# A change to a kernel

A Trainium2 kernel in raw Bass. Each change is traced through the code before it is run; then its result is given, and at the end why.

## The inputs

From the reference program:

~~~python
D_MODEL = 1024
BATCH = 1
SEQ = 256
DEPTH = 2
MEM_LEN = 256
ATTN_HEADS = 8
ATTN_WIDTH = D_MODEL // 2
ATTN_HEAD_DIM = ATTN_WIDTH // ATTN_HEADS
POOL_GROUPS = 4
POOL_WIDTH = D_MODEL // 4
POOL_GROUP_DIM = POOL_WIDTH // POOL_GROUPS
POOL_WINDOWS = (2, 4, 8, 16)
CONV_GROUPS = 4
CONV_WIDTH = D_MODEL // 4
CONV_K = 3
MIX_WIDTH = ATTN_WIDTH + POOL_WIDTH + CONV_WIDTH
IN_SPLIT_WIDTHS = (ATTN_WIDTH, ATTN_WIDTH, ATTN_WIDTH, POOL_WIDTH, CONV_WIDTH, CONV_WIDTH, CONV_WIDTH)
IN_PROJ_WIDTH = sum(IN_SPLIT_WIDTHS)
DILATED_BRANCHES = ((128, 1), (512, 4), (2048, 16))
MAX_WINDOW = 2048
Q_BLOCK = 128
NEG_INF = -1e30
REL_BUCKETS = 32
REL_MAX_DIST = 128
XATTN_HEADS = 4
XATTN_HEAD_DIM = 128
XATTN_WIDTH = XATTN_HEADS * XATTN_HEAD_DIM
D_FF_DENSE = 2816
N_EXPERTS = 8
TOP_K = 2
D_FF_EXPERT = 3584
N_DENSE = (DEPTH + 1) // 2
N_MOE = DEPTH // 2
EPS = 1e-6
kernel_name = "hybrid_dilated_pool_conv_moe_trunk"
_drawn_inputs = setup_inputs
def setup_inputs(seed: int = 0) -> dict:
    key = jax.random.key(seed)
    ks = jax.random.split(key, 24)
    f32 = jnp.float32
    def w(k, shape, fan_in):
        return jax.random.normal(k, shape, f32) * (fan_in ** -0.5)
    def gain(k, shape):
        return 1.0 + 0.02 * jax.random.normal(k, shape, f32)
    return {
        "x": jax.random.normal(ks[0], (BATCH, SEQ, D_MODEL), f32),
        "mem": jax.random.normal(ks[1], (BATCH, MEM_LEN, D_MODEL), f32),
        "rel_bias": 0.5 * jax.random.normal(ks[2], (REL_BUCKETS, ATTN_HEADS), f32),
        "mem_norm_g": gain(ks[3], (D_MODEL,)),
        "mix_norm_g": gain(ks[4], (DEPTH, D_MODEL)),
        "w_in": w(ks[5], (DEPTH, D_MODEL, IN_PROJ_WIDTH), D_MODEL),
        "conv_w": w(ks[6], (DEPTH, CONV_K, CONV_WIDTH), CONV_K),
        "pool_w": w(ks[7], (DEPTH, POOL_GROUPS, POOL_GROUP_DIM, POOL_GROUP_DIM), POOL_GROUP_DIM),
        "pool_scale": gain(ks[8], (DEPTH, POOL_WIDTH)) + 0.1 * jax.random.normal(ks[9], (DEPTH, POOL_WIDTH), f32),
        "w_out": w(ks[10], (DEPTH, MIX_WIDTH, D_MODEL), MIX_WIDTH),
        "xattn_norm_g": gain(ks[11], (DEPTH, D_MODEL)),
        "wq_x": w(ks[12], (DEPTH, D_MODEL, XATTN_WIDTH), D_MODEL),
        "wkv_x": w(ks[13], (DEPTH, D_MODEL, 2 * XATTN_WIDTH), D_MODEL),
        "wo_x": w(ks[14], (DEPTH, XATTN_WIDTH, D_MODEL), XATTN_WIDTH),
        "ffn_norm_g": gain(ks[15], (DEPTH, D_MODEL)),
        "w13_dense": w(ks[16], (N_DENSE, D_MODEL, 2 * D_FF_DENSE), D_MODEL),
        "w2_dense": w(ks[17], (N_DENSE, D_FF_DENSE, D_MODEL), D_FF_DENSE),
        "router_w": w(ks[18], (N_MOE, D_MODEL, N_EXPERTS), D_MODEL),
        "w13_moe": w(ks[19], (N_MOE, N_EXPERTS, D_MODEL, 2 * D_FF_EXPERT), D_MODEL),
        "w2_moe": w(ks[20], (N_MOE, N_EXPERTS, D_FF_EXPERT, D_MODEL), D_FF_EXPERT),
        "final_norm_g": gain(ks[21], (D_MODEL,)),
    }
def setup_inputs(seed=0):
    import zlib
    import numpy as np
    out = dict(_drawn_inputs(seed))
    spreads = {}
    factors = {'mem_norm_g': 4.799, 'xattn_norm_g': 8.0, 'final_norm_g': 7.555, 'ffn_norm_g': 3.043}
    for name, (base, spread) in spreads.items():
        noise = np.random.default_rng([zlib.crc32(name.encode()), seed]).standard_normal(out[name].shape)
        drawn = base * np.exp(spread * noise) if base else spread * noise
        out[name] = __import__('jax').numpy.asarray(drawn.astype(out[name].dtype))
    for name, factor in factors.items():
        out[name] = (out[name] * factor).astype(out[name].dtype)
    return out
~~~

## The kernel

This version passes the check below. Parts that the changes do not touch are left out, as marked.

~~~python
from contextlib import ExitStack
import numpy as np
import concourse.bass as bass
from concourse import mybir
F32, F32R, I32, BF16 = mybir.dt.float32, mybir.dt.float32r, mybir.dt.int32, mybir.dt.bfloat16
ACT = mybir.ActivationFunctionType
ALU = mybir.AluOpType
AX = mybir.AxisListType
P = 128
D = 1024
KD = D // P
T = 256
NT = T // P
DEPTH = 2
EPS = 1e-6
HEADS, DH = 8, 64
# ... lines 17 to 24 left out
FE = 3584
NE = 8
OVER = 3
ITEMS = NE + OVER
FT = 512
UNIT = 2048
RAW = 6
SPLIT = 3
LAYER_UNITS = 24
DENSE_UNITS = 36
ITEM_UNITS = 6 * (FE // FT)
DENSE_STEPS = FD // FT
DENSE_TURNS = DENSE_STEPS + 1
# ... lines 38 to 44 stand in the diff
    d = np.maximum(dist, 1).astype(np.float32)
    large = exact + (np.log(d / exact) / np.log(MAX_DIST / exact) * (BUCKETS - exact)).astype(np.int32)
    large = np.minimum(large, BUCKETS - 1)
    return np.where(dist < exact, dist, large).astype(np.int32)
def shape_constants():
    table = np.zeros((BUCKETS + 1, SKEW_W), np.float32)
    for i in range(SKEW_W):
        dist = T - 1 - i
# ... lines 53 to 66 left out
    less8 = np.tile(np.arange(NE, dtype=np.float32) - NE, (P, NT, 1))
# ... lines 68 to 105 left out
class Chain:
    def __init__(self, eng, sem):
        self.eng, self.sem, self.base, self.n = eng, sem, 0, 0
    def step(self, ins):
        ins.then_inc(self.sem, 1)
        self.n += 1
        return ins
    def wait(self):
        self.eng.wait_ge(self.sem, self.base + self.n)
    def link(self, ins):
        self.step(ins)
        self.wait()
    def restart(self, base):
        self.base, self.n = base, 0
class Stream:
    def __init__(self, first, rounds):
        self.halves, self.rounds = first * 2, rounds
    def upto(self, u, half=1):
        return self.halves + (2 * u + half + 1)
    def landed(self, u):
        return (self.rounds + (u // RAW + 1)) * 16
# ... lines 127 to 129 left out
def _build(nc, io, ctx):
    def sb(name, shape, dt=F32):
        return ctx.enter_context(nc.sbuf_tensor(name, shape, dt))
    sems = {}
    def sem(name):
        if name not in sems:
            sems[name] = ctx.enter_context(nc.semaphore(name))
        return sems[name]
# ... lines 138 to 141 left out
    xn = sb("xn", [P, NT, D])
# ... lines 143 to 149 left out
    bias = sb("bias", [P, HEADS, T])
    qk = sb("qk", [P, 2, PAIRS, T])
    v = sb("v", [P, NT, 512])
    prob = sb("prob", [P, 2, 512])
    probT = sb("probT", [P, 2, 512])
# ... lines 155 to 177 left out
    less8 = sb("less8", [P, NT, NE])
    lg = sb("lg", [P, NT, NE])
    tmp8 = sb("tmp8", [P, NT, NE])
# ... lines 181 to 200 stand in the diff
    iota = mats[:, 3, :]
    xn_flat = xn[:, :, :].rearrange("p t d -> p (t d)")
    qk_flat = qk[:, :, :, :].rearrange("p a b t -> p (a b t)")
    mem_sb = bias[:, :, :].rearrange("p h c -> p (h c)").rearrange("p (t d) -> p t d", t=NT)
    table = probT[0:BUCKETS + 1, 0, 0:SKEW_W]
    skew_rows = prob[0:HEADS, 0, 0:SKEW_W]
    conv_c = xn_flat[:, 0:512].rearrange("p (b t) -> p b t", b=2)
    conv_y = xn_flat[:, 512:1024].rearrange("p (b t) -> p b t", b=2)
    pooled = xn_flat[:, 1024:1536].rearrange("p (b t) -> p b t", b=2)
    y_tok = xn_flat[:, 0:1024].rearrange("p (t f) -> p t f", t=NT)
    hid = qk_flat[:, 0:1024].rearrange("p (t f) -> p t f", t=NT)
# ... lines 212 to 220 stand in the diff
    def hold(eng, name, count):
        eng.wait_ge(sem(name), count)
        eng.sem_inc(sem("held"), 1)
    @block.sync
    def _(sp):
        def load(st, u, src, width=UNIT):
            hold(sp, "raw_free", st.upto(u))
            sp.dma_start(raw[:, u % RAW, 0:width], src).then_inc(sem(f"raw{u % RAW}"), 16)
        sp.dma_start(x[:, :, :], io["x"][0].rearrange("(t p) d -> p t d", p=P)).then_inc(sem("x_in"), 16)
        sp.dma_start(g_row[:, :], io["mix_norm_g"][0].rearrange("(o d) -> o d", o=1).broadcast_to([P, D]))\
            .then_inc(sem("first_gain_in"), 16)
        sp.dma_start(mats[:, :, :], io["mats"]).then_inc(sem("mats_in"), 16)
# ... lines 233 to 258 left out
        sp.wait_ge(sem("info_ready"), 1)
        n_items = sp.value_load(info[0:1, 0:1], min_val=NE, max_val=ITEMS)
# ... lines 261 to 268 left out
        for t in range(NT):
            sp.wait_ge(sem("xn_ready"), 2 * (3 * DEPTH + 1) + t + 1)
            sp.dma_start(io["out"][0, t * P:(t + 1) * P, :], xn[:, t, :]).then_inc(sem("out_done"), 16)
        sp.wait_ge(sem("out_done"), 16 * NT)
    @block.gpsimd
    def _(pool):
# ... lines 275 to 280 left out
        pool.dma_start(rel[0:BUCKETS, :], io["rel_bias"]).then_inc(sem("table_in"), 16)
        pool.dma_start(table, io["bias_table"]).then_inc(sem("table_in"), 16)
        pool.wait_ge(sem("x_in"), 16)
        pool.dma_start(mem_sb, io["mem"][0].rearrange("(t p) d -> p t d", p=P)).then_inc(sem("mem_in"), 16)
        load_gain(1, io["mem_norm_g"])
        pool.dma_start(pool_inv[:, :, :], io["pool_inv"]).then_inc(sem("params_in"), 16)
        pool.wait_ge(sem("skew_rows"), 1)
        pool.dma_start(skew.ap(), skew_rows.unsqueeze(1).broadcast_to([HEADS, P, SKEW_W])).then_inc(sem("skew_out"), 16)
        for l in range(DEPTH):
# ... lines 290 to 295 left out
            pool.dma_start(pool_s[:, :], io["pool_scale"][l].rearrange("(b p) -> p b", p=P), allow_slow_non_contiguous=True)\
                .then_inc(sem("params_in"), 16)
            load_gain(l * 3 + 2, io["xattn_norm_g"][l])
            if l == 0:
                pool.wait_ge(sem("skew_out"), 16)
                pool.dma_start(bias[:, :, :], bass.AP(skew, P - 1, [[SKEW_W - 1, P], [P * SKEW_W, HEADS], [1, T]]))\
                    .then_inc(sem("bias_in"), 16)
                pool.dma_start(router[:, :, :], io["router_w"][0].rearrange("(k p) e -> p k e", p=P))\
# ... lines 304 to 310 stand in the diff
            act.wait_ge(sem(f"raw{u % RAW}"), st.landed(u))
            n = width // 2
            for half in range(2):
                act.wait_ge(sem("unit_used"), st.upto(u, half))
                act.activation(w_hi[:, u % SPLIT, half, 0:n], raw[:, u % RAW, half * n:(half + 1) * n], ACT.Copy)\
                    .then_inc(sem("unit_hi"), 1)
        def norm(m, src):
            act.activation(xn[:, 1, :], src[:, 1, :], ACT.Square, accum_out=ss[:, 1:2])\
# ... lines 319 to 331 left out
        def silu_tiles(width, tiles, g_bank):
            for t in range(tiles):
                act.activation(hid[:, t, 0:width], bank[g_bank + t][:, 0:width], ACT.Silu)\
                    .then_inc(sem("silu"), 1)
        def hidT_hi(width, tiles, g_bank):
            for t in range(tiles):
                n = width // P
                act.activation(yT_hi[:, 0:n, t * P:(t + 1) * P], banks4(g_bank + t)[:, 0:n, :], ACT.Copy)\
                    .then_inc(sem("hidT_hi"), 1)
# ... lines 341 to 345 left out
        with act.Fori(0, DEPTH) as l:
# ... lines 347 to 419 left out
            for t in range(NT):
                act.wait_ge(sem("xyT_mm"), l * 2 + t + 1)
                act.activation(yT_hi[:, 0:4, t * P:(t + 1) * P], banks4(4 + t), ACT.Copy).then_inc(sem("xyT_hi"), 1)
# ... lines 423 to 427 left out
            with act.If(l < 1):
# ... lines 429 to 434 left out
                with act.Fori(1, DENSE_STEPS) as j:
                    sj = Stream(LAYER_UNITS + (j - 1) * 6, LAYER_UNITS // RAW + (j - 1))
                    hi(sj, 4)
                    hi(sj, 5)
                    act.wait_ge(sem("hidT_mm"), j)
# ... lines 440 to 447 left out
                act.wait_ge(sem("hidT_mm"), DENSE_STEPS)
# ... lines 449 to 455 left out
                hi(st, e + 6, 1024)
                act.wait_ge(sem("hidT_mm"), DENSE_STEPS + 1)
                hidT_hi(FT // 2, NT, 2)
                hi(st, e + 7, 1024)
                act.preload_act_table_set("natural_log_exp_and_others")
                act.wait_ge(sem("x_ready"), 4)
                norm(4, x)
                turned_hi(4, (0, 1, 2, 3), xT_hi)
# ... lines 464 to 469 stand in the diff
        def gathered_hi(i):
            for b in range(2):
                act.wait_ge(sem("gather_mm"), i * 2 + b + 1)
# ... lines 473 to 514 stand in the diff
        c = Chain(dve, sem("dve_step"))
        def lo(st, u, width=UNIT):
            n = width // 2
            for half in range(2):
                dve.wait_ge(sem("unit_hi"), st.upto(u, half))
                dve.tensor_tensor(w_lo[:, u % SPLIT, half, 0:n], raw[:, u % RAW, half * n:(half + 1) * n],
                                  w_hi[:, u % SPLIT, half, 0:n].bitcast(F32), ALU.subtract)\
                    .then_inc(sem("raw_free"), 1)
        def rest(out, src, hi_part):
            return dve.tensor_tensor(out, src, hi_part.bitcast(F32), ALU.subtract)
        def norm(m, src):
# ... lines 526 to 529 left out
            dve.tensor_scalar(nw[:, 0, :], ss[:, :], 1.0 / D, EPS, ALU.mult, ALU.add).then_inc(sem("newton"), 1)
            dve.wait_ge(sem("rstd_guess"), m + 1)
            dve.tensor_tensor(nw[:, 1, :], r0[:, :], r0[:, :], ALU.mult).then_inc(sem("newton"), 1)
            dve.wait_ge(sem("newton"), m * 5 + 2)
            dve.tensor_tensor(nw[:, 2, :], nw[:, 0, :], nw[:, 1, :], ALU.mult).then_inc(sem("newton"), 1)
            dve.wait_ge(sem("newton"), m * 5 + 3)
            dve.tensor_scalar(nw[:, 1, :], nw[:, 2, :], -0.5, 1.5, ALU.mult, ALU.add).then_inc(sem("newton"), 1)
            dve.wait_ge(sem("newton"), m * 5 + 4)
            dve.tensor_tensor(rstd[:, :], r0[:, :], nw[:, 1, :], ALU.mult).then_inc(sem("newton"), 1)
# ... lines 539 to 543 left out
            for t in range(NT):
                dve.scalar_tensor_tensor(xn[:, t, :], src[:, t, :], rstd[:, t:t + 1], g_row[:, :],
                                         ALU.mult, ALU.mult).then_inc(sem("xn_ready"), 1)
        def turned_lo(m, banks, dst_hi, dst_lo):
            for i in range(4):
# ... lines 549 to 551 left out
                rest(dst_lo[s], banks4(banks[i]), dst_hi[s]).then_inc(sem("xT_lo"), 1)
        def add_to_x(st, units, banks):
            for col in range(2):
                used(dve, st, units[col])
                for t in range(NT):
                    s = slice(col * 512, (col + 1) * 512)
                    last = dve.tensor_tensor(x[:, t, s], x[:, t, s], bank[banks[2 * col + t]][:, :], ALU.add)
            last.then_inc(sem("x_ready"), 1)
        def gate_tiles(width, tiles, silus):
            for t in range(tiles):
                dve.wait_ge(sem("silu"), silus + (t + 1))
                dve.tensor_tensor(hid[:, t, 0:width], hid[:, t, 0:width], bank[t][:, 0:width], ALU.mult)\
                    .then_inc(sem("hid_ready"), 1)
        def hidT_lo(width, tiles, g_bank, his):
            n = width // P
            for t in range(tiles):
                dve.wait_ge(sem("hidT_hi"), his + (t + 1))
                s = (slice(None), slice(0, n), slice(t * P, (t + 1) * P))
                rest(yT_lo[s], banks4(g_bank + t)[:, 0:n, :], yT_hi[s]).then_inc(sem("hidT_lo"), 1)
        dve.sem_inc(sem("raw_free"), 2 * RAW)
        dve.memset(eps_col[:, :], EPS).then_inc(sem("consts"), 1)
        dve.memset(zeros[:, :], 0.0).then_inc(sem("zeros"), 1)
# ... lines 574 to 580 stand in the diff
        dve.wait_ge(sem("skew_mm"), 1)
        dve.tensor_copy(skew_rows, bank[7][0:HEADS, 0:SKEW_W]).then_inc(sem("skew_rows"), 1)
        dve.sem_inc(sem("x_ready"), 1)
        head = c.n
        with dve.Fori(0, DEPTH) as l:
            l1 = l + 1
            c.restart(l * DVE_LAYER + head)
            st = Stream(l * (LAYER_UNITS + DENSE_UNITS), l * ((LAYER_UNITS + DENSE_UNITS) // RAW))
# ... lines 589 to 604 left out
            def back(buf, k):
                return buf[:, :, 16 - k:16 - k + T]
            dve.wait_ge(sem("bias_in"), 16)
            for i in range(HEADS + 1):
                if i < HEADS:
# ... lines 610 to 617 left out
                    c.wait()
                    dve.tensor_scalar(nmx[:, h % 2, :], mx[:, h % 2, :], -1.0, None, ALU.mult)\
                        .then_inc(sem("logits"), 1)
                if i >= 1:
# ... lines 622 to 625 left out
                    dve.tensor_copy(probT[:, h % 2, 0:3 * P], bank[h % 2][:, 0:3 * P]).then_inc(sem("probT_sb"), 1)
# ... lines 627 to 692 left out
            for i in range(XHEADS + 1):
# ... lines 694 to 702 left out
                if i >= 1:
# ... lines 704 to 707 left out
                    dve.tensor_copy(probT[:, h % 2, :], bank[h % 2][:, :]).then_inc(sem("xprobT_sb"), 1)
# ... lines 709 to 717 left out
            for t in range(NT):
                dve.wait_ge(sem("xyT_hi"), l * 2 + t + 1)
                s = (slice(None), slice(0, 4), slice(t * P, (t + 1) * P))
                rest(yT_lo[s], banks4(4 + t), yT_hi[s]).then_inc(sem("xyT_lo"), 1)
# ... lines 722 to 726 left out
            with dve.If(l < 1):
# ... lines 728 to 731 left out
                with dve.Fori(1, DENSE_STEPS) as j:
                    sj = Stream(LAYER_UNITS + (j - 1) * 6, LAYER_UNITS // RAW + (j - 1))
# ... lines 734 to 750 left out
                lo(st, e + 7, 1024)
# ... lines 752 to 755 left out
            dve.nop()
        assert c.n == DVE_LAYER, c.n
        c.restart(head + DEPTH * DVE_LAYER)
# ... lines 759 to 764 stand in the diff
        dve.tensor_copy(parts_sb, bank[0][0:2 * NE, 0:T]).then_inc(sem("parts_sb"), 1)
        dve.wait_ge(sem("parts_mm"), 1)
        parts = bank[2][:, 0:NT * 2 * NE].rearrange("p (t a e) -> p t a e", t=NT, a=2)
        c.link(dve.tensor_copy(lg_lo[:, :, :], parts[:, :, 1, :]))
        c.link(dve.tensor_tensor(lg[:, :, :], lg_lo[:, :, :], parts[:, :, 0, :], ALU.add))
        def pick_first(best, place, out):
            c.link(dve.tensor_reduce(best, lg[:, :, :], AX.X, ALU.max))
            c.link(dve.tensor_tensor(tmp8[:, :, :], lg[:, :, :], over_experts(best), ALU.is_equal))
            c.link(dve.tensor_tensor(tmp8[:, :, :], tmp8[:, :, :], less8[:, :, :], ALU.mult))
            c.link(dve.tensor_reduce(place, tmp8[:, :, :], AX.X, ALU.min))
            c.link(dve.tensor_tensor(out, less8[:, :, :], over_experts(place), ALU.is_equal))
        pick_first(top[:, 0, :], top[:, 3, :], sel1[:, :, :])
        c.link(dve.scalar_tensor_tensor(lg[:, :, :], sel1[:, :, :], -3e38, lg[:, :, :], ALU.mult, ALU.add))
        pick_first(top[:, 4, :], top[:, 5, :], sel2[:, :, :])
        dve.tensor_tensor(top[:, 1, :], top[:, 4, :], top[:, 0, :], ALU.subtract).then_inc(sem("top_diff"), 1)
        dve.tensor_tensor(mask[:, :, :], sel1[:, :, :], sel2[:, :, :], ALU.add).then_inc(sem("mask"), 1)
        dve.wait_ge(sem("top_exp"), 1)
# ... lines 782 to 872 stand in the diff
        def passes(out, hi_l, lo_l, hi_r, lo_r, start, stop):
            pe.matmul(out, hi_l, hi_r, start=start, stop=False, skip_group_check=True)
            pe.matmul(out, hi_l, lo_r, start=False, stop=False, skip_group_check=True)
            return pe.matmul(out, lo_l, hi_r, start=False, stop=stop, skip_group_check=True)
        def halves(st, u, which=(0, 1)):
            for half in which:
                pe.wait_ge(sem("raw_free"), st.upto(u, half) + 2 * RAW)
                yield half, w_hi[:, u % SPLIT, half, :], w_lo[:, u % SPLIT, half, :]
        def tokens_out(st, u, kn, width, xs, banks, first, last):
            x_hi, x_lo, k_x = xs
            n = kn // 2
            for half, h, lo_ in halves(st, u):
                for t, b in enumerate(banks):
                    for k in range(n):
                        s, r = slice(k * width, (k + 1) * width), slice(t * P, (t + 1) * P)
                        kx = k_x + half * n + k
                        mm = passes(bank[b][:, 0:width], x_hi[:, kx, r], x_lo[:, kx, r], h[:, s], lo_[:, s],
                                    first and half == 0 and k == 0, last and half == 1 and k == n - 1)
                mm.then_inc(sem("unit_used"), 1)
        def features_out(st, u, k0, xs, banks, first, last, which=(0, 1)):
            x_hi, x_lo = xs
            for half, h, lo_ in halves(st, u, which):
                for cb in range(4):
                    out = bank[banks[cb // 2]][:, (cb % 2) * T:(cb % 2) * T + T]
                    for k in range(2):
                        s, kx = slice(k * 512 + cb * P, k * 512 + (cb + 1) * P), k0 + 2 * half + k
                        mm = passes(out, h[:, s], lo_[:, s], x_hi[:, kx, :], x_lo[:, kx, :],
                                    first and half == 0 and k == 0 and cb % 2 == 0, last and half == 1 and k == 1)
                mm.then_inc(sem("unit_used"), 1)
        def norm(m, banks):
            for t in range(NT):
                pe.wait_ge(sem("xn_ready"), m * NT + t + 1)
                for half in range(2):
                    for k in range(4):
# ... lines 907 to 913 stand in the diff
        norm(0, (0, 1, 2, 3))
        pe.wait_ge(sem("table_in"), 32)
        pe.matmul(bank[7][0:HEADS, 0:SKEW_W], rel[:, :], table, start=True, stop=True).then_inc(sem("skew_mm"), 1)
        with pe.Fori(0, DEPTH) as l:
            l1 = l + 1
            st = Stream(l * (LAYER_UNITS + DENSE_UNITS), l * ((LAYER_UNITS + DENSE_UNITS) // RAW))
# ... lines 920 to 934 left out
            for i in range(HEADS + 2):
# ... lines 936 to 944 left out
                if 1 <= i <= HEADS:
# ... lines 946 to 951 left out
                    for b in range(3):
                        mm = pe.transpose(bank[h % 2][:, b * P:(b + 1) * P], prob[:, h % 2, b * P:(b + 1) * P], ident)
                    mm.then_inc(sem("probT_mm"), 1)
# ... lines 955 to 966 left out
            for t in range(NT):
                pe.wait_ge(sem("y_tok"), l * 2 + t + 1)
                for k in range(4):
                    mm = pe.transpose(bank[4 + t][:, k * P:(k + 1) * P], y_tok[:, t, k * P:(k + 1) * P], ident)
                mm.then_inc(sem("yTok_mm"), 1)
            hold(pe, "params_in", l * 48 + 64)
            hold(pe, "pooled", l1)
            for b in range(2):
                for g in range(2):
                    r = slice(g * 64, g * 64 + 64)
                    mm = pe.matmul(bank[2][r, b * T:(b + 1) * T], pool_w[r, b, :], pooled[r, b, :],
# ... lines 978 to 997 left out
            for i in range(XHEADS + 2):
# ... lines 999 to 1014 left out
                if i >= 2:
# ... lines 1016 to 1020 left out
                    for t in range(NT):
                        for b in range(2):
                            a = (2 * t + b) * P
                            mm = pe.matmul(bank[6 + t][:, d], probT[:, h % 2, a:a + P], v[:, b, d],
                                           start=(b == 0), stop=(b == 1))
                    mm.then_inc(sem("xpv_mm"), 1)
            for t in range(NT):
                pe.wait_ge(sem("xy_tok"), l * 2 + t + 1)
                for k in range(4):
                    mm = pe.transpose(bank[4 + t][:, k * P:(k + 1) * P], y_tok[:, t, k * P:(k + 1) * P], ident)
# ... lines 1031 to 1037 left out
            def up(st, u, between, width, xs, banks):
                for m in range(2):
                    if m == 1 and between is not None:
                        between()
                    tokens_out(st, u + m, 4, width, (xs[0], xs[1], 4 * m), banks, m == 0, m == 1)
            def turn(width, tiles):
                for t in range(tiles):
                    for k in range(width // P):
                        mm = pe.transpose(bank[2 + t][:, k * P:(k + 1) * P], hid[:, t, k * P:(k + 1) * P], ident)
                mm.then_inc(sem("hidT_mm"), 1)
            def down(st, u, tiles, short=False, last=False):
                for m in range(2):
                    for half, h, lo_ in halves(st, u + m):
                        k = m if short else 2 * m + half
                        for t in range(tiles):
                            r = slice(t * P, (t + 1) * P)
                            for col in ((half,) if short else (0, 1)):
                                s = slice(0, 512) if short else slice(col * 512, (col + 1) * 512)
                                b = bank[4 + (2 * col + t if tiles == 2 else col)]
                                mm = passes(b[:, :], yT_hi[:, k, r], yT_lo[:, k, r], h[:, s], lo_[:, s],
                                            False, last and m == 1 and (short or half == 1))
                        mm.then_inc(sem("unit_used"), 1)
            def clear(banks):
                for b in banks:
                    pe.matmul(bank[b][:, :], zeros[:, 0:P], zeros[:, :], start=True, stop=False, skip_group_check=True)
            with pe.If(l < 1):
                st = Stream(LAYER_UNITS, LAYER_UNITS // RAW)
                up(st, 0, lambda: pe.wait_ge(sem("xT_lo"), 16), FT, xs, (0, 1))
                up(st, 2, None, FT, xs, (2, 3))
                clear((4, 5, 6, 7))
                with pe.Fori(1, DENSE_STEPS) as j:
                    sj = Stream(LAYER_UNITS + (j - 1) * 6, LAYER_UNITS // RAW + (j - 1))
                    pe.wait_ge(sem("hid_ready"), j * NT)
                    up(sj, 4, lambda: turn(FT, NT), FT, xs, (0, 1))
                    pe.wait_ge(sem("hidT_lo"), j * NT)
# ... lines 1073 to 1075 left out
                pe.wait_ge(sem("hid_ready"), DENSE_STEPS * NT)
                up(st, e, lambda: turn(FT, NT), FT // 2, xs, (0, 1))
                pe.wait_ge(sem("hidT_lo"), DENSE_STEPS * NT)
                up(st, e + 2, None, FT // 2, xs, (2, 3))
                down(st, e + 4, NT)
                pe.wait_ge(sem("hid_ready"), (DENSE_STEPS + 1) * NT)
                turn(FT // 2, NT)
                pe.wait_ge(sem("hidT_lo"), (DENSE_STEPS + 1) * NT)
# ... lines 1084 to 1086 left out
        pe.wait_ge(sem("xT_lo"), 16 * DEPTH - 4)
        pe.wait_ge(sem("router_lo"), 1)
        for k in range(KD):
            for part in (xT_hi, xT_lo):
                mm = pe.matmul(bank[0][0:2 * NE, 0:T], router_parts[:, k, :], part[:, k, :],
                               start=(k == 0 and part is xT_hi), stop=(k == KD - 1 and part is xT_lo))
        mm.then_inc(sem("router_mm"), 1)
        pe.wait_ge(sem("parts_sb"), 1)
        for t in range(NT):
            mm = pe.transpose(bank[2][:, t * 2 * NE:(t + 1) * 2 * NE], parts_sb[:, t * P:(t + 1) * P],
                              ident[0:2 * NE, 0:2 * NE])
        mm.then_inc(sem("parts_mm"), 1)
        pe.wait_ge(sem("mask"), 1)
        pe.matmul(bank[1][:, 0:NE], before, mask[:, 0, :], start=True, stop=True)
        pe.matmul(bank[1][:, NE:2 * NE], ones, mask[:, 0, :], start=True, stop=False)
# ... lines 1102 to 1156 stand in the diff
_CUT = ("w_in", "w_out", "wq_x", "wkv_x", "wo_x", "w13_dense", "w2_dense", "w13_moe", "w2_moe")
def kernel(**inputs):
    import concourse.bacc as bacc
    from concourse.bass_utils import run_bass_kernel_spmd
    nc = bacc.Bacc("TRN2", target_bir_lowering=False, num_devices=1)
    arrays, io = {}, {}
# ... lines 1163 to 1167 left out
    for name, a in given.items():
        arrays[f"in_{name}"] = a
        io[name] = nc.dram_tensor(f"in_{name}", a.shape, mybir.dt.from_np(a.dtype), kind="ExternalInput").ap()
    io["out"] = nc.dram_tensor("out", (1, T, D), F32, kind="ExternalOutput").ap()
# ... lines 1172 to 1174 left out
~~~

## The check

Each version is built for the chip and then run in the instruction-level simulator with its race detector on. The run must end, and the outputs must be finite and agree with the reference within bounds. A version can fail by a data race, a semaphore race, a deadlock, NaN or inf, wrong values, a read of memory that it has not written, or a refusal by the build. The simulator fills memory that was never written with NaN and refuses most reads of bytes that still belong to an earlier tile.

## Change 1, to the kernel above

~~~diff
--- before.py
+++ after.py
@@ -38,7 +38,6 @@
 ITEM_STEPS = FE // FT
 MOE_BASE = DEPTH * LAYER_UNITS + DENSE_UNITS
 DVE_LAYER = 37
-ITEM_CHAIN = 1
 SKEW_W = 384
 def _bucket(dist):
     exact = BUCKETS // 2
@@ -181,20 +180,20 @@
     sel1 = sb("sel1", [P, NT, NE])
     sel2 = sb("sel2", [P, NT, NE])
     mask = sb("mask", [P, NT, NE])
-    gates = sb("gates", [P, NT, NE])
     top = sb("top", [P, 8, NT])
     over = sb("over", [P, NE])
     pick = sb("pick", [P, OVER, NE])
     first = sb("first", [P, OVER + 1])
-    places = sb("places", [P, ITEMS + 1, 2, NT])
-    now = sb("now", [P, 2, 2, NT])
+    base = sb("base", [P, NE])
+    row = sb("row", [P, 2, NT])
+    row_i = sb("row_i", [P, 2, NT], I32)
     info = sb("info", [1, OVER + 1], I32)
     parts_sb = probT[0:2 * NE, 1, 0:T]
     S = prob[:, 0, 0:NT * P].rearrange("p (t r) -> p t r", t=NT)
-    Sg = prob[:, 1, 0:NT * P].rearrange("p (t r) -> p t r", t=NT)
-    SgT = probT[:, 0, 0:NT * P].rearrange("p (t r) -> p t r", t=NT)
     bank = [ctx.enter_context(nc.psum_tensor(f"bank{i}", [P, 512], F32)) for i in range(8)]
     skew = nc.dram_tensor("skew", [HEADS, P, SKEW_W], F32, kind="Internal")
+    sent = nc.dram_tensor("sent", [(ITEMS + 1) * P, D], F32, kind="Internal").ap()
+    done = nc.dram_tensor("done", [(ITEMS + 1) * P, D], F32, kind="Internal").ap()
     ident = mats[:, 0, :]
     before = mats[:, 1, :]
     ones = mats[:, 2, :]
@@ -212,9 +211,11 @@
     y_sb = qk_flat[:, 1024:2048]
     xgT_hi = yT_hi[:, 4:8, :].rearrange("p k t -> p (k t)").rearrange("p (k r) -> p k r", k=KD)
     xgT_lo = yT_lo[:, 4:8, :].rearrange("p k t -> p (k t)").rearrange("p (k r) -> p k r", k=KD)
+    xg = xn[:, 0, :]
+    back_rows = (bias[:, 0:4, :].rearrange("p h c -> p (h c)"), bias[:, 4:8, :].rearrange("p h c -> p (h c)"),
+                 v[:, :, :].rearrange("p t c -> p (t c)"), probT[:, :, :].rearrange("p t c -> p (t c)"))
     def banks4(b):
         return bank[b][:, :].rearrange("p (k t) -> p k t", t=P)
-    SCATTER = (3, 1, 6, 7)
     block = ctx.enter_context(nc.Block())
     def used(eng, st, u):
         eng.wait_ge(sem("unit_used"), st.upto(u) + 2 * SPLIT)
@@ -304,7 +305,51 @@
                     .then_inc(sem("router_in"), 16)
                 pool.dma_start(less8[:, :, :], io["less8"]).then_inc(sem("router_in"), 16)
             load_gain(l * 3 + 3, io["ffn_norm_g"][l])
+            if l == 0:
+                pool.dma_start(sent.rearrange("(r p) d -> p r d", p=T),
+                               io["x"][0].unsqueeze(1).broadcast_to([T, (ITEMS + 1) * P // T, D]))\
+                    .then_inc(sem("sent_filled"), 16)
+                pool.dma_start(done[NE * P:(ITEMS + 1) * P, :].rearrange("(r p) d -> p r d", p=T),
+                               io["x"][0].unsqueeze(1).broadcast_to([T, (OVER + 1) * P // T, D]))\
+                    .then_inc(sem("done_filled"), 16)
             load_gain(l * 3 + 4, io["mix_norm_g"][l + 1] if l + 1 < DEPTH else io["final_norm_g"])
+        def place(c, t):
+            return bass.IndirectOffsetOnAxis(ap=row_i[:, c, t:t + 1], axis=0)
+        def fetch(i):
+            pool.dma_start(xg, sent[i * P:(i + 1) * P, :]).then_inc(sem("xg_in"), 16)
+        def send_back(i):
+            pool.wait_ge(sem("rows_sb"), 2 * (i + 2))
+            pool.dma_start(done[i * P:(i + 1) * P, :], y_sb).then_inc(sem("rows_out"), 16)
+            pool.wait_ge(sem("rows_out"), 16 * (i + 1))
+            pool.sem_inc(sem("y_free"), 1)
+        pool.sem_inc(sem("y_free"), 1)
+        pool.wait_ge(sem("sent_filled"), 16)
+        pool.wait_ge(sem("done_filled"), 16)
+        pool.wait_ge(sem("rows_known"), 1)
+        for c in range(2):
+            for t in range(NT):
+                pool.indirect_dma_start(sent, place(c, t), xn[:, t, :], None).then_inc(sem("sent"), 16)
+                pool.wait_ge(sem("sent"), 16 * (c * NT + t + 1))
+        pool.wait_ge(sem("gather_mm"), 2)
+        fetch(1)
+        for i in range(NE):
+            pool.wait_ge(sem("gather_mm"), (i + 2) * 2)
+            fetch(i + 2)
+            send_back(i)
+        pool.wait_ge(sem("info_ready"), 1)
+        n_items = pool.value_load(info[0:1, 0:1], min_val=NE, max_val=ITEMS)
+        for i in range(NE, ITEMS):
+            with pool.If(n_items > i):
+                pool.wait_ge(sem("gather_mm"), (i + 2) * 2)
+                if i + 2 <= ITEMS:
+                    fetch(i + 2)
+                send_back(i)
+                pool.nop()
+            pool.nop()
+        for c in range(2):
+            for t in range(NT):
+                pool.indirect_dma_start(back_rows[c * NT + t], None, done, place(c, t))\
+                    .then_inc(sem(f"back{c * NT + t}"), 16)
     @block.scalar
     def _(act):
         def hi(st, u, width=UNIT):
@@ -464,6 +509,8 @@
             act.nop()
         act.wait_ge(sem("router_in"), 32)
         act.activation(router_parts[:, :, 0:NE], router[:, :, :], ACT.Copy).then_inc(sem("router_hi"), 1)
+        for u in range(SPLIT):
+            hi(Stream(MOE_BASE, MOE_BASE // RAW), u)
         act.wait_ge(sem("top_diff"), 1)
         act.activation(top[:, 2, :], top[:, 1, :], ACT.Exp).then_inc(sem("top_exp"), 1)
         act.preload_act_table(ACT.Silu)
@@ -473,42 +520,49 @@
                 act.activation(xgT_hi[:, 4 * b:4 * b + 4, :], banks4(6 + b), ACT.Copy).then_inc(sem("gather_hi"), 1)
         def rows_out(i):
             act.wait_ge(sem("unit_used"), i * (2 * ITEM_UNITS) + 2 * (MOE_BASE + SPLIT))
+            act.wait_ge(sem("y_free"), i)
             for col in range(2):
                 act.activation(y_sb[:, col * 512:(col + 1) * 512], bank[4 + col][:, :], ACT.Copy)\
                     .then_inc(sem("rows_sb"), 1)
+        def item(i, first=False):
+            st = Stream(i * ITEM_UNITS + MOE_BASE, i * (ITEM_UNITS // RAW) + MOE_BASE // RAW)
+            if not first:
+                hi(st, 0)
+                hi(st, 1)
+                rows_out(i)
+                hi(st, 2)
+            for u in range(3, 6):
+                hi(st, u)
+            used(act, st, 3)
+            silu_tiles(FT, 1, 2)
+            with act.Fori(1, ITEM_STEPS) as j:
+                sj = Stream(i * ITEM_UNITS + (j - 1) * 6 + MOE_BASE,
+                            i * (ITEM_UNITS // RAW) + (j - 1) + MOE_BASE // RAW)
+                act.wait_ge(sem("hidT_mm"), i * ITEM_STEPS + j + DENSE_TURNS)
+                hidT_hi(FT, 1, 2)
+                for u in range(6, 10):
+                    hi(sj, u)
+                used(act, sj, 7)
+                silu_tiles(FT, 1, 2)
+                hi(sj, 10)
+                hi(sj, 11)
+            act.wait_ge(sem("hidT_mm"), i * ITEM_STEPS + ITEM_STEPS + DENSE_TURNS)
+            hidT_hi(FT, 1, 2)
+            gathered_hi(i + 1)
         act.sem_inc(sem("rows_sb"), 2)
         gathered_hi(0)
+        item(0, first=True)
+        with act.Fori(1, NE) as i:
+            item(i)
         act.wait_ge(sem("info_ready"), 1)
         n_items = act.value_load(info[0:1, 0:1], min_val=NE, max_val=ITEMS)
-        with act.Fori(0, ITEMS) as i:
+        with act.Fori(NE, ITEMS) as i:
             with act.If(n_items > i):
-                st = Stream(i * ITEM_UNITS + MOE_BASE, i * (ITEM_UNITS // RAW) + MOE_BASE // RAW)
-                hi(st, 0)
-                hi(st, 1)
-                with act.If(i > 0):
-                    rows_out(i)
-                for u in range(2, 6):
-                    hi(st, u)
-                used(act, st, 3)
-                silu_tiles(FT, 1, 2)
-                with act.Fori(1, ITEM_STEPS) as j:
-                    sj = Stream(i * ITEM_UNITS + (j - 1) * 6 + MOE_BASE,
-                                i * (ITEM_UNITS // RAW) + (j - 1) + MOE_BASE // RAW)
-                    act.wait_ge(sem("hidT_mm"), i * ITEM_STEPS + j + DENSE_TURNS)
-                    hidT_hi(FT, 1, 2)
-                    for u in range(6, 10):
-                        hi(sj, u)
-                    used(act, sj, 7)
-                    silu_tiles(FT, 1, 2)
-                    hi(sj, 10)
-                    hi(sj, 11)
-                act.wait_ge(sem("hidT_mm"), i * ITEM_STEPS + ITEM_STEPS + DENSE_TURNS)
-                hidT_hi(FT, 1, 2)
-                gathered_hi(i + 1)
+                item(i)
             act.nop()
         rows_out(n_items)
         act.preload_act_table_set("natural_log_exp_and_others")
-        act.wait_ge(sem("x_final"), 1)
+        act.wait_ge(sem("combined"), 4)
         norm(3 * DEPTH + 1, x)
     @block.vector
     def _(dve):
@@ -574,7 +628,7 @@
         c.step(dve.memset(conv_u[:, :, :], 0.0))
         c.step(dve.memset(pool_a[:, :, :], 0.0))
         c.step(dve.memset(pool_b[:, :, :], 0.0))
-        c.link(dve.memset(places[:, :, :, :], -1.0))
+        c.wait()
         dve.wait_ge(sem("x_in"), 16)
         norm(0, x)
         turned_lo(0, (0, 1, 2, 3), xT_hi, xT_lo)
@@ -759,6 +813,8 @@
         dve.wait_ge(sem("router_in"), 32)
         dve.wait_ge(sem("router_hi"), 1)
         rest(router_parts[:, :, NE:2 * NE], router[:, :, :], router_parts[:, :, 0:NE]).then_inc(sem("router_lo"), 1)
+        for u in range(SPLIT):
+            lo(Stream(MOE_BASE, MOE_BASE // RAW), u)
         dve.wait_ge(sem("router_mm"), 1)
         def over_experts(ap):
             return ap.unsqueeze(2).broadcast_to([P, NT, NE])
@@ -782,91 +838,76 @@
         c.link(dve.tensor_scalar(top[:, 6, :], top[:, 2, :], 1.0, None, ALU.add))
         c.link(dve.reciprocal(top[:, 7, :], top[:, 6, :]))
         c.link(dve.tensor_tensor(top[:, 6, :], top[:, 2, :], top[:, 7, :], ALU.mult))
-        c.step(dve.tensor_tensor(sel1[:, :, :], sel1[:, :, :], over_experts(top[:, 7, :]), ALU.mult))
-        c.link(dve.tensor_tensor(sel2[:, :, :], sel2[:, :, :], over_experts(top[:, 6, :]), ALU.mult))
-        c.link(dve.tensor_tensor(gates[:, :, :], sel1[:, :, :], sel2[:, :, :], ALU.add))
         dve.wait_ge(sem("rank_mm"), 1)
         dve.wait_ge(sem("mask"), 1)
         rank = bank[1][:, 0:NT * NE].rearrange("p (t e) -> p t e", t=NT)
         c.link(dve.scalar_tensor_tensor(tmp8[:, :, :], rank, 1.0, mask[:, :, :], ALU.add, ALU.mult))
         c.link(dve.tensor_scalar(tmp8[:, :, :], tmp8[:, :, :], -1.0, None, ALU.add))
-        c.step(dve.tensor_copy(places[:, 0:NE, 0, :].rearrange("p e t -> p t e"), tmp8[:, :, :]))
-        c.step(dve.tensor_copy(places[:, 0:NE, 1, :].rearrange("p e t -> p t e"), gates[:, :, :]))
-        def select(out, places_of, with_gate):
-            for t in range(NT):
-                if with_gate:
-                    last = dve.tensor_scalar(out[:, t, :], iota, places_of[:, 0, t:t + 1], places_of[:, 1, t:t + 1],
-                                             ALU.is_equal, ALU.mult)
-                else:
-                    last = dve.tensor_scalar(out[:, t, :], iota, places_of[:, 0, t:t + 1], None, ALU.is_equal)
-            return last
-        c.wait()
-        select(S, places[:, 0, :, :], False).then_inc(sem("select"), 1)
+        for t in range(NT):
+            last = dve.tensor_scalar(S[:, t, :], iota, tmp8[:, t, 0:1], None, ALU.is_equal)
+        last.then_inc(sem("select"), 1)
+        def gathered_lo(i):
+            for b in range(2):
+                dve.wait_ge(sem("gather_hi"), i * 2 + b + 1)
+                rest(xgT_lo[:, 4 * b:4 * b + 4, :], banks4(6 + b), xgT_hi[:, 4 * b:4 * b + 4, :])\
+                    .then_inc(sem("gather_lo"), 1)
+        gathered_lo(0)
         c.link(dve.tensor_scalar(over[:, :], bank[1][:, 2 * NE:3 * NE], float(P), None, ALU.is_gt))
+        c.step(dve.tensor_scalar(base[:, :], less8[:, 0, :], float(P), float(NE * P), ALU.mult, ALU.add))
+        c.step(dve.tensor_scalar(lg[:, :, :], tmp8[:, :, :], float(P), None, ALU.is_ge))
         c.link(dve.tensor_reduce(first[:, 0:1], over[:, :], AX.X, ALU.add))
         c.link(dve.tensor_scalar(first[:, 0:1], first[:, 0:1], float(NE), None, ALU.add))
-        c.link(dve.tensor_scalar(lg[:, :, :], tmp8[:, :, :], -float(P - 1), None, ALU.add))
+        c.link(dve.tensor_tensor(tmp8[:, :, :], tmp8[:, :, :], base[:, :].unsqueeze(1).broadcast_to([P, NT, NE]), ALU.add))
+        c.link(dve.tensor_scalar(base[:, :], base[:, :], -1.0, None, ALU.mult))
         for k in range(OVER):
             c.link(dve.tensor_tensor(pick[:, k, :], over[:, :], less8[:, 0, :], ALU.mult))
             c.link(dve.tensor_reduce(first[:, k + 1:k + 2], pick[:, k, :], AX.X, ALU.min))
             c.link(dve.tensor_scalar(pick[:, k, :], less8[:, 0, :], first[:, k + 1:k + 2], None, ALU.is_equal))
             c.link(dve.tensor_tensor(over[:, :], over[:, :], pick[:, k, :], ALU.subtract))
-            picked = pick[:, k, :].unsqueeze(1).broadcast_to([P, NT, NE])
-            c.link(dve.tensor_tensor(tmp8[:, :, :], lg[:, :, :], picked, ALU.mult))
-            c.link(dve.tensor_reduce(top[:, 0, :], tmp8[:, :, :], AX.X, ALU.add))
-            c.step(dve.tensor_scalar(places[:, NE + k, 0, :], top[:, 0, :], -1.0, None, ALU.add))
-            c.link(dve.tensor_tensor(tmp8[:, :, :], gates[:, :, :], picked, ALU.mult))
-            c.link(dve.tensor_reduce(places[:, NE + k, 1, :], tmp8[:, :, :], AX.X, ALU.add))
+            c.link(dve.scalar_tensor_tensor(base[:, :], pick[:, k, :], float((NE + k - 1) * P), base[:, :],
+                                            ALU.mult, ALU.add))
+        c.link(dve.tensor_tensor(lg[:, :, :], lg[:, :, :], base[:, :].unsqueeze(1).broadcast_to([P, NT, NE]), ALU.mult))
+        c.link(dve.tensor_tensor(tmp8[:, :, :], tmp8[:, :, :], lg[:, :, :], ALU.add))
+        for k, chosen in enumerate((sel1, sel2)):
+            c.link(dve.tensor_tensor(chosen[:, :, :], chosen[:, :, :], tmp8[:, :, :], ALU.mult))
+            c.link(dve.tensor_reduce(row[:, k, :], chosen[:, :, :], AX.X, ALU.add))
+        dve.tensor_copy(row_i[:, :, :], row[:, :, :]).then_inc(sem("rows_known"), 1)
         c.link(dve.tensor_scalar(first[:, 1:OVER + 1], first[:, 1:OVER + 1], float(NE), float(NE - 1), ALU.add, ALU.min))
         dve.tensor_copy(info[0:1, :], first[0:1, :]).then_inc(sem("info_ready"), 1)
+        def item(i, first=False):
+            st = Stream(i * ITEM_UNITS + MOE_BASE, i * (ITEM_UNITS // RAW) + MOE_BASE // RAW)
+            for u in range(SPLIT if first else 0, 5):
+                lo(st, u)
+            gate_tiles(FT, 1, i * ITEM_STEPS + NT * DENSE_TURNS)
+            lo(st, 5)
+            with dve.Fori(1, ITEM_STEPS) as j:
+                sj = Stream(i * ITEM_UNITS + (j - 1) * 6 + MOE_BASE,
+                            i * (ITEM_UNITS // RAW) + (j - 1) + MOE_BASE // RAW)
+                hidT_lo(FT, 1, 2, i * ITEM_STEPS + (j - 1) + NT * DENSE_TURNS)
+                for u in range(6, 10):
+                    lo(sj, u)
+                gate_tiles(FT, 1, i * ITEM_STEPS + j + NT * DENSE_TURNS)
+                lo(sj, 10)
+                lo(sj, 11)
+            hidT_lo(FT, 1, 2, i * ITEM_STEPS + (ITEM_STEPS - 1) + NT * DENSE_TURNS)
+            gathered_lo(i + 1)
+        item(0, first=True)
+        with dve.Fori(1, NE) as i:
+            item(i)
         dve.wait_ge(sem("info_ready"), 1)
         n_items = dve.value_load(info[0:1, 0:1], min_val=NE, max_val=ITEMS)
-        def gathered_lo(i):
-            for b in range(2):
-                dve.wait_ge(sem("gather_hi"), i * 2 + b + 1)
-                rest(xgT_lo[:, 4 * b:4 * b + 4, :], banks4(6 + b), xgT_hi[:, 4 * b:4 * b + 4, :])\
-                    .then_inc(sem("gather_lo"), 1)
-        def add_rows(i):
-            for n in range(4):
-                t, s = n // 2, slice(n % 2 * 512, (n % 2 + 1) * 512)
-                dve.wait_ge(sem("scatter_mm"), i * 4 + n + 1)
-                dve.tensor_tensor(x[:, t, s], x[:, t, s], bank[SCATTER[n]][:, :], ALU.add)\
-                    .then_inc(sem("scatter_add"), 1)
-        dve.sem_inc(sem("SgT"), 1)
-        gathered_lo(0)
-        routed = head + DEPTH * DVE_LAYER + c.n
-        with dve.Fori(0, ITEMS) as i:
+        with dve.Fori(NE, ITEMS) as i:
             with dve.If(n_items > i):
-                c.restart(i * ITEM_CHAIN + routed)
-                st = Stream(i * ITEM_UNITS + MOE_BASE, i * (ITEM_UNITS // RAW) + MOE_BASE // RAW)
-                for u in range(5):
-                    lo(st, u)
-                gate_tiles(FT, 1, i * ITEM_STEPS + NT * DENSE_TURNS)
-                with dve.If(i > 0):
-                    add_rows(i)
-                lo(st, 5)
-                c.link(dve.tensor_copy(now[:, :, :, :], places[:, bass.ds(i, 2), :, :]))
-                select(Sg, now[:, 0, :, :], True).then_inc(sem("select_gated"), 1)
-                dve.wait_ge(sem("gather_mm"), i * 2 + 2)
-                select(S, now[:, 1, :, :], False).then_inc(sem("select"), 1)
-                with dve.Fori(1, ITEM_STEPS) as j:
-                    sj = Stream(i * ITEM_UNITS + (j - 1) * 6 + MOE_BASE,
-                                i * (ITEM_UNITS // RAW) + (j - 1) + MOE_BASE // RAW)
-                    hidT_lo(FT, 1, 2, i * ITEM_STEPS + (j - 1) + NT * DENSE_TURNS)
-                    for u in range(6, 10):
-                        lo(sj, u)
-                    gate_tiles(FT, 1, i * ITEM_STEPS + j + NT * DENSE_TURNS)
-                    lo(sj, 10)
-                    lo(sj, 11)
-                hidT_lo(FT, 1, 2, i * ITEM_STEPS + (ITEM_STEPS - 1) + NT * DENSE_TURNS)
-                dve.wait_ge(sem("select_mm"), i + 1)
-                dve.tensor_copy(SgT[:, :, :], bank[1][:, 0:NT * P].rearrange("p (t r) -> p t r", t=NT))\
-                    .then_inc(sem("SgT"), 1)
-                gathered_lo(i + 1)
+                item(i)
             dve.nop()
-        add_rows(n_items)
-        hold(dve, "scatter_add", n_items * 4)
-        dve.sem_inc(sem("x_final"), 1)
+        for k, gate in enumerate((top[:, 7, :], top[:, 6, :])):
+            for t in range(NT):
+                dve.wait_ge(sem(f"back{k * NT + t}"), 16)
+                if k:
+                    dve.wait_ge(sem("combined"), t + 1)
+                dve.scalar_tensor_tensor(x[:, t, :], back_rows[k * NT + t], gate[:, t:t + 1], x[:, t, :],
+                                         ALU.mult, ALU.add).then_inc(sem("combined"), 1)
+        dve.wait_ge(sem("combined"), 4)
         norm(3 * DEPTH + 1, x)
     @block.tensor
     def _(pe):
@@ -907,7 +948,6 @@
                         a = (4 * half + k) * P
                         mm = pe.transpose(bank[banks[2 * t + half]][:, k * P:(k + 1) * P], xn[:, t, a:a + P], ident)
                     mm.then_inc(sem("xT_mm"), 1)
-        pe.sem_inc(sem("scatter_mm"), 4)
         pe.sem_inc(sem("unit_used"), 2 * SPLIT)
         pe.wait_ge(sem("mats_in"), 16)
         pe.wait_ge(sem("zeros"), 1)
@@ -1102,55 +1142,50 @@
         pe.matmul(bank[1][:, NE:2 * NE], before, mask[:, 1, :], start=False, stop=True)
         pe.matmul(bank[1][:, 2 * NE:3 * NE], ones, mask[:, 0, :], start=True, stop=False)
         pe.matmul(bank[1][:, 2 * NE:3 * NE], ones, mask[:, 1, :], start=False, stop=True).then_inc(sem("rank_mm"), 1)
-        def gather(i):
-            pe.wait_ge(sem("select"), i + 1)
+        pe.wait_ge(sem("select"), 1)
+        for b in range(2):
+            for k in range(4):
+                a = (4 * b + k) * P
+                for t in range(NT):
+                    mm = pe.matmul(bank[6 + b][:, k * P:(k + 1) * P], xn[:, t, a:a + P], S[:, t, :],
+                                   start=(t == 0), stop=(t == NT - 1))
+            mm.then_inc(sem("gather_mm"), 1)
+        def turn_rows(i):
+            pe.wait_ge(sem("xg_in"), i * 16)
             for b in range(2):
                 for k in range(4):
                     a = (4 * b + k) * P
-                    for t in range(NT):
-                        mm = pe.matmul(bank[6 + b][:, k * P:(k + 1) * P], xn[:, t, a:a + P], S[:, t, :],
-                                       start=(t == 0), stop=(t == NT - 1))
+                    mm = pe.transpose(bank[6 + b][:, k * P:(k + 1) * P], xg[:, a:a + P], ident)
                 mm.then_inc(sem("gather_mm"), 1)
-        def scatter(i):
+        gs = (xgT_hi, xgT_lo)
+        def item(i):
+            st = Stream(i * ITEM_UNITS + MOE_BASE, i * (ITEM_UNITS // RAW) + MOE_BASE // RAW)
+            pe.wait_ge(sem("gather_lo"), i * 2 + 2)
+            up(st, 0, None, FT, gs, (0,))
+            up(st, 2, None, FT, gs, (2,))
             pe.wait_ge(sem("rows_sb"), i * 2 + 2)
-            pe.wait_ge(sem("SgT"), i + 1)
-            for n in range(4):
-                t, col = n // 2, n % 2
-                pe.matmul(bank[SCATTER[n]][:, :], SgT[:, t, :], y_sb[:, col * 512:(col + 1) * 512],
-                          start=True, stop=True).then_inc(sem("scatter_mm"), 1)
-        gather(0)
+            clear((4, 5))
+            with pe.Fori(1, ITEM_STEPS) as j:
+                sj = Stream(i * ITEM_UNITS + (j - 1) * 6 + MOE_BASE,
+                            i * (ITEM_UNITS // RAW) + (j - 1) + MOE_BASE // RAW)
+                pe.wait_ge(sem("hid_ready"), i * ITEM_STEPS + j + NT * DENSE_TURNS)
+                up(sj, 4, lambda: turn(FT, 1), FT, gs, (0,))
+                pe.wait_ge(sem("hidT_lo"), i * ITEM_STEPS + j + NT * DENSE_TURNS)
+                up(sj, 6, None, FT, gs, (2,))
+                down(sj, 8, 1)
+            pe.wait_ge(sem("hid_ready"), i * ITEM_STEPS + ITEM_STEPS + NT * DENSE_TURNS)
+            turn(FT, 1)
+            turn_rows(i + 1)
+            pe.wait_ge(sem("hidT_lo"), i * ITEM_STEPS + ITEM_STEPS + NT * DENSE_TURNS)
+            down(st, 4 + 6 * (ITEM_STEPS - 1), 1, last=True)
+        with pe.Fori(0, NE) as i:
+            item(i)
         pe.wait_ge(sem("info_ready"), 1)
         n_items = pe.value_load(info[0:1, 0:1], min_val=NE, max_val=ITEMS)
-        gs = (xgT_hi, xgT_lo)
-        with pe.Fori(0, ITEMS) as i:
+        with pe.Fori(NE, ITEMS) as i:
             with pe.If(n_items > i):
-                st = Stream(i * ITEM_UNITS + MOE_BASE, i * (ITEM_UNITS // RAW) + MOE_BASE // RAW)
-                pe.wait_ge(sem("gather_lo"), i * 2 + 2)
-                up(st, 0, None, FT, gs, (0,))
-                up(st, 2, None, FT, gs, (2,))
-                with pe.If(i > 0):
-                    scatter(i)
-                clear((4, 5))
-                with pe.Fori(1, ITEM_STEPS) as j:
-                    sj = Stream(i * ITEM_UNITS + (j - 1) * 6 + MOE_BASE,
-                                i * (ITEM_UNITS // RAW) + (j - 1) + MOE_BASE // RAW)
-                    pe.wait_ge(sem("hid_ready"), i * ITEM_STEPS + j + NT * DENSE_TURNS)
-                    up(sj, 4, lambda: turn(FT, 1), FT, gs, (0,))
-                    pe.wait_ge(sem("hidT_lo"), i * ITEM_STEPS + j + NT * DENSE_TURNS)
-                    up(sj, 6, None, FT, gs, (2,))
-                    down(sj, 8, 1)
-                pe.wait_ge(sem("hid_ready"), i * ITEM_STEPS + ITEM_STEPS + NT * DENSE_TURNS)
-                turn(FT, 1)
-                pe.wait_ge(sem("select_gated"), i + 1)
-                for t in range(NT):
-                    mm = pe.transpose(bank[1][:, t * P:(t + 1) * P], Sg[:, t, :], ident)
-                mm.then_inc(sem("select_mm"), 1)
-                gather(i + 1)
-                pe.wait_ge(sem("hidT_lo"), i * ITEM_STEPS + ITEM_STEPS + NT * DENSE_TURNS)
-                down(st, 4 + 6 * (ITEM_STEPS - 1), 1, last=True)
+                item(i)
             pe.nop()
-        pe.wait_ge(sem("gather_lo"), n_items * 2 + 2)
-        scatter(n_items)
 _INPUTS = ("x", "mem", "rel_bias", "mem_norm_g", "mix_norm_g", "w_in", "conv_w", "pool_w", "pool_scale", "w_out",
            "xattn_norm_g", "wq_x", "wkv_x", "wo_x", "ffn_norm_g", "w13_dense", "w2_dense", "router_w", "w13_moe",
            "w2_moe", "final_norm_g")
~~~

### Trace

1. The diff, in order.
   - Constants: `ITEM_CHAIN` goes.
   - Buffers: `gates`, `places`, `now`, `Sg`, `SgT` go; `base`, `row`, `row_i` and DRAM `sent`, `done` come, each DRAM tensor 12*128 = 1536 rows.
   - Aliases: `xg = xn[:, 0, :]`; `back_rows` over `bias`, `v`, `probT`; `SCATTER` goes.
   - Pool: fills of `sent` and `done`, four scatters, `fetch`, `send_back`, four gathers; semaphores `y_free`, `xg_in`, `rows_out`, `sent`, `back0..3`.
   - Scalar: three early `hi` units, `item`, a `y_free` wait, `combined` for `x_final`.
   - Vector: a `c.wait()`, three early `lo` units, row arithmetic, `item`, the combine.
   - Tensor: one gather by matmul, then `turn_rows` into banks 6 and 7; the scatter matmuls and bank 1 transposes go.

2. Row numbers. `less8` holds e-8, so `base` = (e-8)*128+1024 = 128e. A chosen token has `tmp8` = rank, then 128e+rank. For a k-th overfull expert, `base` becomes -128e+(7+k)*128. Where rank >= 128 the result is (7+k)*128+rank = (8+k)*128+(rank-128). Expert 3, rank 130, k=0 gives 1026, row 2 of item 8. Four experts above 128 would need at least 516 of 512 choices, so three extra items suffice. With `over` empty the minimum is 0, no `less8` entry equals 0, and `pick` is zero. The sums are exact integers, and `row_i` gets them before `rows_known`.

3. Is `tmp8` overwritten while the select instructions read it? Those are not in the chain. But `gathered_lo(0)` follows, and waits for `gather_hi`, which needs `gather_mm`, which needs `select`. The add into `tmp8` comes later; closed. `base` and `lg` are stepped, and the next link waits for both. `sel1` and `sel2` are overwritten after the wait on `mask`.

4. Early units. MOE_BASE = 2*24+36 = 84, so rounds are 14 and the first slots are raw 0, 1, 2. `hi` waits for `landed`; `lo` waits for `unit_hi`. `item(0, first=True)` resumes at unit 3 on both engines, so each unit is split once. Could the sync engine load them only after `info_ready`, which the vector engine now produces after `lo`? That would be a cycle. Lines 233 to 258 and 261 to 268, which hold these loads, are left out; the printed lines do not show it. `min_val=NE` and the three expert entries of `info` fit eight loads that need no count.

5. DRAM contents. The `sent` fill covers six copies of 256 rows; pool waits for `sent_filled` and `done_filled` before any scatter. Scatters are separated by waits at 16, 32, 48, 64. `done` rows 0 to 1023 come from `send_back(0..7)`, rows 1024 to 1535 from the fill or later items. Each `send_back` waits for `rows_out` before continuing, so the gathers read landed rows. No row is unwritten.

6. The y buffer. `rows_sb` starts at 2. `rows_out(1)` raises it to 4; `send_back(0)` waits for 2*(0+2) = 4. `rows_out(2)` waits for `y_free` 2: one initial increment plus one after `send_back(0)` landed. In the middle, `send_back(4)` waits for 12, reached by `rows_out(5)`. With n_items = 8, the final `rows_out(8)` waits for `y_free` 8, given after `send_back(6)`, and raises `rows_sb` to 18 for `send_back(7)`. No cycle. Tensor waits for `rows_sb` 2i+2 before clearing banks 4 and 5.

7. Banks. `turn_rows(i+1)` writes banks 6 and 7 after the item's opening wait on `gather_lo` 2i+2. Bank 2 is turned only after `hid_ready`. Item 0 overwrites banks 0 and 2 after the vector reads that precede `gather_lo`. Bank 1 is read after `rank_mm`.

8. Row fetches. `fetch(1)` needs `gather_mm` 2, after the matmul gather has read `xn`, and follows the waited scatters. At i=0, pool waits for 4, so `turn_rows(1)` has finished, and issues `fetch(2)`. At i=4, `gather_mm` 12 admits `fetch(6)`, which `turn_rows(6)` consumes at `xg_in` 96. At i=7, `gather_mm` 18 says `turn_rows(8)` is done, and pool issues `fetch(9)`.

9. Who consumes `fetch(9)`? `turn_rows(9)` sits in item 8, which runs only when n_items > 8. With n_items = 8 nothing waits for `xg_in` 144. For 9 or 10 the same holds of `fetch(10)` or `fetch(11)`; only at 11 does the guard `if i + 2 <= ITEMS` leave no extra fetch. With 512 choices over eight experts the mean is 64, so 11 items is improbable.

10. Does another wait order that write before the next use of `xn[:, 0, :]`? The final norm writes it: `dve.scalar_tensor_tensor(xn[:, t, :], ...)` with t=0, and sync then sends it out. Before that the vector engine waits for `back0..3` and `combined` 4. The back DMAs stand behind `fetch(9)` on pool, but pool never waits for `xg_in`. The Trainium skill's page "DMA: Bandwidth & Descriptors" says two DMAs through the same engine are not ordered, and gives the completion semaphore as the author's ordering. It also says every SWDGE engine posts an increment that lands after that engine's earlier writes, so on silicon the later `back` counts may in fact cover the fetch. That is an argument across semaphores; no wait in the code names the fetch. The author's own waits between scatters on one queue, and separate `back` semaphores, treat DMAs there as unordered. The place stays open as a write against a write.

11. Combine. The four `back_rows` views over `bias`, `v` and `probT` have 1024 columns each; their earlier readers precede the `rows_sb` chain. The second pair waits for `combined` 1 and 2 before rewriting `x`. Gates are `top[:, 7]` and `top[:, 6]`, matching `sel1` and `sel2`. Sound.

12. Weighing. Values, counts and banks close. The remaining fault is the surplus fetch into `xn[:, 0, :]`, unwaited whenever fewer than 11 items run, against the final norm's writes. Its detection depends on whether later completions on the same queue count as an order. The forecast is a reported data race, with a real chance that the queue's order covers it; the unseen sync loads in step 4 rank below.

Verdict before the run: it fails with a data race (chance of passing: 42 in 100).

### Result

The version passed the check. It also gave the right result on a Trainium2 chip.

## Why change 1 passed

A near version produced NaN or inf:

~~~text
NonfiniteError: sent has 55296 nan elements, 42.1875%
~~~

From that version to this one:

~~~diff
--- before.py
+++ after.py
@@ -194,5 +194,5 @@
     skew = nc.dram_tensor("skew", [HEADS, P, SKEW_W], F32, kind="Internal")
     sent = nc.dram_tensor("sent", [(ITEMS + 1) * P, D], F32, kind="Internal").ap()
-    done = nc.dram_tensor("done", [ITEMS * P, D], F32, kind="Internal").ap()
+    done = nc.dram_tensor("done", [(ITEMS + 1) * P, D], F32, kind="Internal").ap()
     ident = mats[:, 0, :]
     before = mats[:, 1, :]
@@ -306,4 +306,11 @@
                 pool.dma_start(less8[:, :, :], io["less8"]).then_inc(sem("router_in"), 16)
             load_gain(l * 3 + 3, io["ffn_norm_g"][l])
+            if l == 0:
+                pool.dma_start(sent.rearrange("(r p) d -> p r d", p=T),
+                               io["x"][0].unsqueeze(1).broadcast_to([T, (ITEMS + 1) * P // T, D]))\
+                    .then_inc(sem("sent_filled"), 16)
+                pool.dma_start(done[NE * P:(ITEMS + 1) * P, :].rearrange("(r p) d -> p r d", p=T),
+                               io["x"][0].unsqueeze(1).broadcast_to([T, (OVER + 1) * P // T, D]))\
+                    .then_inc(sem("done_filled"), 16)
             load_gain(l * 3 + 4, io["mix_norm_g"][l + 1] if l + 1 < DEPTH else io["final_norm_g"])
         def place(c, t):
@@ -312,9 +319,11 @@
             pool.dma_start(xg, sent[i * P:(i + 1) * P, :]).then_inc(sem("xg_in"), 16)
         def send_back(i):
-            pool.wait_ge(sem("rows_sb"), 2 * (i + 1))
+            pool.wait_ge(sem("rows_sb"), 2 * (i + 2))
             pool.dma_start(done[i * P:(i + 1) * P, :], y_sb).then_inc(sem("rows_out"), 16)
             pool.wait_ge(sem("rows_out"), 16 * (i + 1))
             pool.sem_inc(sem("y_free"), 1)
         pool.sem_inc(sem("y_free"), 1)
+        pool.wait_ge(sem("sent_filled"), 16)
+        pool.wait_ge(sem("done_filled"), 16)
         pool.wait_ge(sem("rows_known"), 1)
         for c in range(2):
@@ -541,4 +550,5 @@
             hidT_hi(FT, 1, 2)
             gathered_hi(i + 1)
+        act.sem_inc(sem("rows_sb"), 2)
         gathered_hi(0)
         item(0, first=True)
@@ -1154,5 +1164,5 @@
             up(st, 0, None, FT, gs, (0,))
             up(st, 2, None, FT, gs, (2,))
-            pe.wait_ge(sem("rows_sb"), i * 2)
+            pe.wait_ge(sem("rows_sb"), i * 2 + 2)
             clear((4, 5))
             with pe.Fori(1, ITEM_STEPS) as j:
~~~

The riskiest access is `pool.dma_start(xg, sent[i * P:(i + 1) * P, :])`. It reads all 128 rows of an expert's block, while the scatters `pool.indirect_dma_start(sent, place(c, t), xn[:, t, :], None)` write only the rows of tokens that chose the expert.

The fill of `sent` with `io["x"][0]` closes this. It covers 12 * 128 = 1536 rows as six copies of 256, and `pool.wait_ge(sem("sent_filled"), 16)` puts it before the first scatter. Spare rows are therefore finite, and no token's row number names them.

The near version lacked both lines. Its message, 55296 NaN elements at 42.1875%, gives 55296 / 0.421875 = 131072 = 128 * 1024: one fetched block, with 55296 / 1024 = 54 unwritten rows and 74 written. The message does not say which block; `fetch(1)` is likely. The rule, never-written memory is NaN, comes from the check. The `rows_sb` edits only shift the count by 2.

The surplus `fetch(9)` (if eight items run) is issued on pool before the four `back` gathers, whose full counts the vector engine awaits. By the Trainium skill's "DMA: Bandwidth & Descriptors", all 16 SWDGE engines post an increment, each landing after that engine's earlier writes. So the fetch has landed before the final norm writes `xn`.

The trace in hindsight. Step 10 went wrong. It wrote that "no wait in the code names the fetch" and left the place open, though it had just given the rule that closes it. Its contrary rule, that two DMAs through one engine are not ordered, concerns a later DMA touching an earlier one's bytes. Here the second writer is the vector engine, which waits for 16 on each `back` semaphore. The printed order shows the point: `fetch(i + 2)` precedes `send_back(i)`, whose `rows_out` wait is also for a later SWDGE DMA's full count, and all four gathers follow. The author's waits between scatters show caution; they prove nothing about this pair.

Step 12 ranked this possible fault as the forecast. Step 5 reached the right conclusion about `sent`, but did not say that an expert with fewer than 128 tokens leaves spare rows which `fetch` still reads. Recounted, the semaphore values in steps 6, 8 and 9 stand.

To carry over. When a matmul gather becomes a scatter into DRAM and a whole-block read, check what writes the rows no token reaches. For a surplus SWDGE transfer, check whether a later SWDGE DMA's full count is awaited before its destination is rewritten.
